# Pinned program order for the fast FFN loop's Scalar and Vector work, with the gating product of each trip moved into the weight-split stream

A Trainium2 kernel in Tile, reviewed for correctness before it was run.

## The reference

~~~python
import math
import jax, jax.numpy as jnp
from jax import lax
import numpy as np
D_MODEL = 1024
BATCH = 1
SEQ = 512
DEPTH = 2
HG_HEADS = 4
HG_DK = 128
HG_DV = 128
HG_WIDTH = HG_HEADS * HG_DK
HG_CHUNK = 64
AT_HEADS = 8
AT_KV_HEADS = 2
AT_HEAD_DIM = 64
AT_WIDTH = AT_HEADS * AT_HEAD_DIM
AT_KV_WIDTH = AT_KV_HEADS * AT_HEAD_DIM
WINDOW = 128
ATT_BLOCK = 128
N_BRANCH = 2
D_FF = 2816
N_NORMS = 6
EPS = 1e-6
IN_SIZES = (HG_WIDTH, HG_WIDTH, HG_WIDTH, HG_WIDTH,
            AT_WIDTH, AT_KV_WIDTH, AT_KV_WIDTH, D_MODEL, D_MODEL)
D_IN = sum(IN_SIZES)
IN_SPLITS = tuple(int(v) for v in np.cumsum(IN_SIZES)[:-1])
kernel_name = "hybrid_hgrn2_swa_sink_macaron"
def rms_norm(x, gain):
    xf = x.astype(jnp.float32)
    y = xf * lax.rsqrt(jnp.mean(xf * xf, axis=-1, keepdims=True) + EPS)
    return (y * gain.astype(jnp.float32)).astype(x.dtype)
def swiglu(h, w_gate, w_up, w_down):
    return (jax.nn.silu(h @ w_gate) * (h @ w_up)) @ w_down
def alibi_slopes(n_heads):
    idx = jnp.arange(1, n_heads + 1, dtype=jnp.float32)
    return jnp.exp2(-8.0 * idx / n_heads)
def hgrn2_mixer(q, f_logit, i, g_out, lb, head_gain):
    B, S, _ = q.shape
    dt = q.dtype
    nc = S // HG_CHUNK
    lb = lb.astype(jnp.float32)
    z = f_logit.astype(jnp.float32)
    log_f = jnp.logaddexp(jnp.log(lb), jnp.log1p(-lb) + jax.nn.log_sigmoid(z))
    k = (1.0 - lb) * jax.nn.sigmoid(-z)
    qf = jax.nn.silu(q.astype(jnp.float32))
    vf = i.astype(jnp.float32)
    def to_chunks(t, d):
        return t.reshape(B, nc, HG_CHUNK, HG_HEADS, d).transpose(1, 0, 3, 2, 4)
    qc, kc, vc, gc = (to_chunks(qf, HG_DK), to_chunks(k, HG_DK),
                      to_chunks(vf, HG_DV), to_chunks(log_f, HG_DK))
    causal = jnp.tril(jnp.ones((HG_CHUNK, HG_CHUNK), dtype=bool))
    def step(state, inp):
        qb, kb, vb, gb = inp
        G = jnp.cumsum(gb, axis=2)
        o_inter = jnp.einsum('bhtd,bhde->bhte', qb * jnp.exp(G), state)
        diff = G[:, :, :, None, :] - G[:, :, None, :, :]
        decay = jnp.exp(jnp.where(causal[:, :, None], diff, -jnp.inf))
        scores = jnp.einsum('bhtd,bhtsd,bhsd->bhts', qb, decay, kb)
        o = o_inter + jnp.einsum('bhts,bhse->bhte', scores, vb)
        G_last = G[:, :, -1:, :]
        new_state = (jnp.exp(G_last[:, :, 0, :])[..., None] * state
                     + jnp.einsum('bhsd,bhse->bhde', kb * jnp.exp(G_last - G), vb))
        return new_state, o
    state0 = jnp.zeros((B, HG_HEADS, HG_DK, HG_DV), jnp.float32)
    _, o = lax.scan(step, state0, (qc, kc, vc, gc))
    o = o.transpose(1, 0, 3, 2, 4).reshape(B, S, HG_HEADS, HG_DV)
    o = o * lax.rsqrt(jnp.mean(o * o, axis=-1, keepdims=True) + EPS) * head_gain.astype(jnp.float32)
    o = o.reshape(B, S, HG_WIDTH) * jax.nn.silu(g_out.astype(jnp.float32))
    return o.astype(dt)
def swa_sink_attention(q, k, v, sinks):
    B, S, _ = q.shape
    dt = q.dtype
    L = ATT_BLOCK
    nb = S // L
    G = AT_HEADS // AT_KV_HEADS
    qb = q.reshape(B, nb, L, AT_KV_HEADS, G, AT_HEAD_DIM)
    kb = k.reshape(B, nb, L, AT_KV_HEADS, AT_HEAD_DIM)
    vb = v.reshape(B, nb, L, AT_KV_HEADS, AT_HEAD_DIM)
    pad = ((0, 0), (1, 0), (0, 0), (0, 0), (0, 0))
    kk = jnp.concatenate([jnp.pad(kb[:, :-1], pad), kb], axis=2)
    vv = jnp.concatenate([jnp.pad(vb[:, :-1], pad), vb], axis=2)
    s = jnp.einsum('bnqhgd,bnkhd->bnhgqk', qb, kk).astype(jnp.float32) * (AT_HEAD_DIM ** -0.5)
    qi = jnp.arange(L)[:, None] + L
    kj = jnp.arange(2 * L)[None, :]
    dist = qi - kj
    in_window = (dist >= 0) & (dist < WINDOW)
    key_exists = (jnp.arange(nb)[:, None] * L + kj - L) >= 0
    mask = in_window[None] & key_exists[:, None, :]
    slopes = alibi_slopes(AT_HEADS).reshape(AT_KV_HEADS, G)
    s = s - slopes[:, :, None, None] * dist.astype(jnp.float32)
    s = jnp.where(mask[None, :, None, None], s, -jnp.inf)
    sink = jnp.broadcast_to(sinks.astype(jnp.float32).reshape(AT_KV_HEADS, G)[None, None, :, :, None, None],
                            s.shape[:-1] + (1,))
    p = jax.nn.softmax(jnp.concatenate([s, sink], axis=-1), axis=-1)[..., :-1]
    out = jnp.einsum('bnhgqk,bnkhd->bnqhgd', p.astype(dt), vv)
    return out.reshape(B, S, AT_WIDTH)
def setup_inputs(seed: int = 0) -> dict:
    key = jax.random.key(seed)
    ks = jax.random.split(key, 16)
    f32 = jnp.float32
    def w(k, shape, fan_in):
        return jax.random.normal(k, shape, f32) * (fan_in ** -0.5)
    return {
        "x": jax.random.normal(ks[0], (BATCH, SEQ, D_MODEL), f32),
        "norm_gains": 1.0 + 0.1 * jax.random.normal(ks[1], (DEPTH, N_NORMS, D_MODEL), f32),
        "w_ffn1_gate": w(ks[2], (DEPTH, D_MODEL, D_FF), D_MODEL),
        "w_ffn1_up": w(ks[3], (DEPTH, D_MODEL, D_FF), D_MODEL),
        "w_ffn1_down": w(ks[4], (DEPTH, D_FF, D_MODEL), D_FF),
        "w_in": w(ks[5], (DEPTH, D_MODEL, D_IN), D_MODEL),
        "hgrn_lower_bounds": jax.random.normal(ks[6], (DEPTH, HG_WIDTH), f32),
        "hgrn_head_gain": 1.0 + 0.1 * jax.random.normal(ks[7], (DEPTH, HG_DV), f32),
        "attn_sinks": 0.5 * jax.random.normal(ks[8], (DEPTH, AT_HEADS), f32),
        "w_branch_hgrn": w(ks[9], (DEPTH, HG_WIDTH, D_MODEL), HG_WIDTH),
        "w_branch_attn": w(ks[10], (DEPTH, AT_WIDTH, D_MODEL), AT_WIDTH),
        "w_out": w(ks[11], (DEPTH, D_MODEL, D_MODEL), D_MODEL),
        "w_ffn2_gate": w(ks[12], (DEPTH, D_MODEL, D_FF), D_MODEL),
        "w_ffn2_up": w(ks[13], (DEPTH, D_MODEL, D_FF), D_MODEL),
        "w_ffn2_down": w(ks[14], (DEPTH, D_FF, D_MODEL), D_FF),
    }
def reference(x, norm_gains, w_ffn1_gate, w_ffn1_up, w_ffn1_down, w_in, hgrn_lower_bounds,
              hgrn_head_gain, attn_sinks, w_branch_hgrn, w_branch_attn, w_out,
              w_ffn2_gate, w_ffn2_up, w_ffn2_down):
    lb_all = jnp.cumsum(jax.nn.softmax(hgrn_lower_bounds.astype(jnp.float32), axis=0), axis=0)
    lb_all = lb_all - lb_all[0:1]
    for l in range(DEPTH):
        gn = norm_gains[l]
        h = rms_norm(x, gn[0])
        x = x + 0.5 * rms_norm(swiglu(h, w_ffn1_gate[l], w_ffn1_up[l], w_ffn1_down[l]), gn[1])
        h = rms_norm(x, gn[2])
        proj = h @ w_in[l]
        hq, hf, hi, hg, aq, ak, av, gate_a, gate_b = jnp.split(proj, IN_SPLITS, axis=-1)
        y_hg = hgrn2_mixer(hq, hf, hi, hg, lb_all[l], hgrn_head_gain[l]) @ w_branch_hgrn[l]
        y_at = swa_sink_attention(aq, ak, av, attn_sinks[l]) @ w_branch_attn[l]
        mixed = jax.nn.sigmoid(gate_a) * y_hg + jax.nn.sigmoid(gate_b) * y_at
        x = x + rms_norm(mixed @ w_out[l], gn[3])
        h = rms_norm(x, gn[4])
        x = x + 0.5 * rms_norm(swiglu(h, w_ffn2_gate[l], w_ffn2_up[l], w_ffn2_down[l]), gn[5])
    return x
_drawn_inputs = setup_inputs
def setup_inputs(seed=0):
    import zlib
    import numpy as np
    out = dict(_drawn_inputs(seed))
    spreads = {}
    factors = {'attn_sinks': 3.018}
    for name, (base, spread) in spreads.items():
        noise = np.random.default_rng([zlib.crc32(name.encode()), seed]).standard_normal(out[name].shape)
        drawn = base * np.exp(spread * noise) if base else spread * noise
        out[name] = __import__('jax').numpy.asarray(drawn.astype(out[name].dtype))
    for name, factor in factors.items():
        out[name] = (out[name] * factor).astype(out[name].dtype)
    return out
~~~

## The kernel before

This version passed the check below.

Parts that the change does not touch are left out, as marked.

~~~python
from contextlib import ExitStack
import concourse.bass as bass
import concourse.tile as tile
from concourse import mybir
from concourse._compat import with_exitstack
F32 = mybir.dt.float32
F32R = mybir.dt.float32r
I32 = mybir.dt.int32
AF = mybir.ActivationFunctionType
ALU = mybir.AluOpType
AX = mybir.AxisListType
PSUM = bass.MemoryType.PSUM
P = 128
D = 1024
S = 512
DEPTH = 2
KT = D // P
TT = S // P
D_FF = 2816
FT = D_FF // P
H = 4
NH = 8
HD = 64
EPS = 1e-6
LEVELS = (1, 2, 4, 8, 16, 32, 64)
MASKS = [(m, n) for b in LEVELS[:-1:2] for m, n in ((b, b), (2 * b, 2 * b), (2 * b, b))] + [(64, 64)]
SLOTS = 61
WAIT = dict(
    first=0.0, spread=2300.0, squares=1700.0, lay=34500.0, laid=770.0, normed=7600.0, final=2600.0,
    head=2600.0, level=5000.0, last=3400.0, chunks=2600.0, blocks=350.0, norm=2370.0, gate=8000.0,
    values=1200.0, scores=2000.0, exp=9000.0, shares=4500.0, turn=1900.0, turned=3000.0, rest=1200.0, lent=4200.0, apart=4000.0, block=2000.0, pair=4000.0, att0=1260.0, att1=12300.0,
)
W32, WS, AHEAD, TAIL, PLAIN, FIRST, EARLY, LATE = 4, 6, 3, 4, 4, 7, 4, 8
TURN = 0
LEAD = 8
ORDER = ("p1", "p6", "p2", "p7", "p5", "p4", "p3")
DMAS = ()
HEADS = (0, 4, 1, 5, 2, 6, 3, 7)
@with_exitstack
def trunk(ctx: ExitStack, tc: tile.TileContext, xin, wall, gains, lbT, hgain, sinks, c_dist, c_mask, c_ident, out):
    nc = tc.nc
    cp = ctx.enter_context(tc.tile_pool(name="cp", bufs=1))
    sb = ctx.enter_context(tc.tile_pool(name="sb", bufs=1))
    ps = ctx.enter_context(tc.tile_pool(name="ps", bufs=1, space=PSUM))
    dr = ctx.enter_context(tc.tile_pool(name="dr", bufs=1, space=bass.MemoryType.DRAM))
# ... lines 46 to 54 left out
    def big(dt=F32, shape=None):
        return sb.tile(shape or [P, S], dt, tag="s", name=nm("s"), bufs=SLOTS)
    def small(shape, tag, bufs=4, dt=F32):
        return sb.tile(shape, dt, tag=tag, name=nm(tag), bufs=bufs)
    def acc():
        return ps.tile([P, S], F32, tag="acc", name=nm("acc"), bufs=5)
    def aux():
        return ps.tile([P, S], F32, tag="aux", name=nm("aux"), bufs=3)
    def const(shape, name, dt=F32):
        return cp.tile(shape, dt, tag=name, name=name)
# ... lines 65 to 97 left out
            order.t += max(n / 2.4, 27.0) * (2 if lhsT.shape[1] == 64 and n < 256 else 4)
        else:
            order.t += max(n / 2.4, 107.0)
    def transpose(o, src):
        nc.tensor.transpose(o, src, ident)
        order.t += 107.0
    g_sb = const([P, DEPTH, 6, KT], "g_sb")
    nc.scalar.dma_start(g_sb, gains)
    xs = [big() for _ in range(KT)]
    nc.sync.dma_start(xs[0], xin[:, 0, :])
    x_d = dr.tile([TT, 2, P, S], F32, name="x_d")
    rows_d = dr.tile([DEPTH * 6 * KT, P], F32, name="rows_d")
    ones = const([P, P], "ones")
    nc.vector.memset(ones, 1.0)
    eps_t = const([P, 1], "eps_t")
    nc.vector.memset(eps_t, EPS)
    p = aux()
    for _ in range(15):
        mm(p[:, :P], ones, ones, True, True)
    pin = tc.keep_in_program_order
    class Item:
        def __init__(self, kind, u, left=8):
            self.kind, self.u, self.left = kind, u, left
    class Stream:
        def __init__(self):
            self.n, self.wall = 0, 0
            self.items = []
            self.raw, self.dma = {}, 0
            self.done, self.flight = 0, 0
            self.cur, self.c = 0, 0
            self.src = {}
            self.pinned = False
            self.most = AHEAD
            self.side, self.freed = {}, 0
        def plain(self, n, kind="u"):
            self.items += [Item(kind, self.n + i) for i in range(n)]
            for i in range(n):
                self.src.setdefault(self.n + i, self.wall + i)
            self.n += n
            self.wall += n
        def pairs(self, n):
            for _ in range(n):
                self.items += [Item("a", self.n), Item("b", self.n), Item("c", self.n), Item("d", self.n, 4)]
                for i in range(2):
                    self.src.setdefault(self.n + i, self.wall + i)
                self.n += 2
                self.wall += 2
        def gates(self):
            u, v, h = self.n, self.wall, (slice(0, D // 2), slice(D // 2, D))
            self.src[u + 1] = [(h[0], wall[v + 1][:, h[1]]), (h[1], wall[v + 2][:, h[0]])]
            self.src[u + 2] = [(h[0], wall[v + 1][:, h[0]]), (h[1], wall[v + 2][:, h[1]])]
            self.pairs(1)
            self.plain(1)
        def rows(self, kt, fast):
            u0 = self.wall
            def pieces(j, h):
                b = [(4 * h + i) * kt + 2 * j for i in range(4)]
                return [(slice(i * 2 * P, (i + 1) * 2 * P), wall[u0 + n // 8][:, n % 8 * P : (n % 8 + 2) * P]) for i, n in enumerate(b)]
            def unit(j, h):
                c = 2 * j * P
                self.src[self.n] = [(None, wall[u0 + 4 * h : u0 + 4 * h + 4, :, c : c + 2 * P].rearrange("u p c -> p u c"))] if kt == 8 else pieces(j, h)
                self.plain(1)
            j0, later = LEAD // 2 if fast else 0, []
            if fast:
                for j in range(j0):
                    unit(j, 0)
                u = self.n
# ... lines 165 to 184 left out
        def load(self, upto):
            while self.dma < min(upto, self.n):
                w = sb.tile([P, D], F32, tag="w32", name=nm("w32"), bufs=W32)
# ... lines 188 to 203 left out
        def quarter(self, it):
            self.load(it.base + 4)
            q, h = it.q, (slice(0, S), slice(S, D))
            if it.kind in ("p1", "p2", "p5", "p4"):
                w = [self.raw[it.u][:, c] for c in h]
                if it.kind == "p4":
                    for c in range(2):
                        pin(nc.vector.tensor_tensor(w[c], w[c], self.t2[q][c], op=ALU.add))
            elif it.kind == "p6":
                t = sb.tile([P, D], F32, tag="tt", name=nm("tt"), bufs=2)
                self.t2[q] = w = [t[:, c] for c in h]
                for c in range(2):
                    t1 = self.raw[it.u][:, h[c]]
                    pin(nc.vector.tensor_tensor(t1, t1, self.b12[q][c], op=ALU.subtract))
                    pin(nc.vector.tensor_tensor(w[c], t1, self.b22[q][c], op=ALU.subtract))
            elif it.kind == "p3":
                w = self.b22[q]
            elif it.kind == "p7":
                w = self.b12[q]
                for c in range(2):
                    pin(nc.vector.tensor_tensor(w[c], w[c], self.b22[q][c], op=ALU.add))
            it.hi = sb.tile([P, D], F32R, tag="whi", name=nm("whi"), bufs=WS)
            it.lo = sb.tile([P, D], F32R, tag="wlo", name=nm("wlo"), bufs=WS)
            for c in range(2):
                nc.scalar.copy(it.hi[:, h[c]], w[c])
                if it.kind in DMAS:
                    nc.scalar.mul(it.lo[:, h[c]], w[c], -1.0)
                    nc.gpsimd.dma_start(it.lo[:, h[c]].bitcast(F32), w[c], accum_op=ALU.add)
                else:
                    nc.vector.tensor_tensor(it.lo[:, h[c]], w[c], it.hi[:, h[c]].bitcast(F32), op=ALU.subtract)
            self.done += 1
            self.flight += 1
            if it.kind in ("p5", "p4"):
                self.raw.pop(it.u)
                self.freed += 1
                self.load(self.freed + W32)
        def split(self):
            it = self.items[self.done]
            if it.kind[0] == "p":
                return self.quarter(it)
            u, last = it.u, it.kind in "uvd"
            self.load(u + (1 if it.kind in "uv" else 2))
            it.hi = sb.tile([P, D], F32R, tag="whi", name=nm("whi"), bufs=WS)
            it.lo = sb.tile([P, D], F32R, tag="wlo", name=nm("wlo"), bufs=WS)
            w, h = self.raw[u], (slice(0, D // 2), slice(D // 2, D))
            cols = (slice(0, D),)
            if it.kind == "u" and u == 0:
                cols = h
            if it.kind in "bcd":
                v = self.raw[u + 1]
            if it.kind == "b":
                self.t13 = sb.tile([P, D], F32, tag="tt", name=nm("tt"), bufs=2)
                pin(nc.vector.tensor_tensor(self.t13[:, h[0]], w[:, h[0]], v[:, h[0]], op=ALU.add))
                pin(nc.vector.tensor_tensor(self.t13[:, h[1]], v[:, h[0]], v[:, h[1]], op=ALU.add))
                w = self.t13
            elif it.kind == "c":
                t = sb.tile([P, D], F32, tag="tt", name=nm("tt"), bufs=2)
                pin(nc.vector.tensor_tensor(t[:, h[0]], self.t13[:, h[0]], v[:, h[1]], op=ALU.add))
                pin(nc.vector.tensor_tensor(t[:, h[1]], t[:, h[0]], w[:, h[1]], op=ALU.add))
                w = t
            elif it.kind == "d":
                w = v
                cols = h[1:]
            for c in cols:
                i = nc.scalar.copy(it.hi[:, c], w[:, c])
                if u < 3 or self.pinned:
                    pin(i)
                if it.kind in "vad":
                    nc.scalar.mul(it.lo[:, c], w[:, c], -1.0)
                    nc.gpsimd.dma_start(it.lo[:, c].bitcast(F32), w[:, c], accum_op=ALU.add)
                else:
                    nc.vector.tensor_tensor(it.lo[:, c], w[:, c], it.hi[:, c].bitcast(F32), op=ALU.subtract)
            self.done += 1
            self.flight += 1
            if last:
                nu = u + (1 if it.kind in "uv" else 2)
                for i in range(u, nu):
                    self.raw.pop(i)
                    self.freed += 1
                self.load(self.freed + W32)
        def ahead(self):
            while self.done < min(len(self.items), self.cur + 1 + self.most) and self.flight < WS:
                self.split()
        def need(self, i):
            self.ahead()
            while self.done <= i:
                assert self.flight < WS
                self.split()
            return self.items[i]
        def next(self, n=1, uses=1):
            c = self.c
            assert c + n <= 8
            it = self.need(self.cur)
            it.left += n * (uses - 1)
            self.c = (c + n) % 8
            if self.c == 0:
                self.cur += 1
            return it, n, it.hi[:, c * P : (c + n) * P], it.lo[:, c * P : (c + n) * P]
        def whole(self):
            assert self.c == 0
            it = self.need(self.cur)
            self.cur += 1
            return it
        def block(self, it, c):
            return it, 1, it.hi[:, c * P : (c + 1) * P], it.lo[:, c * P : (c + 1) * P]
        def used(self, b):
            b[0].left -= b[1]
            if b[0].left == 0:
                self.flight -= 1
            self.ahead()
    ws = Stream()
    def mm3(o, st, mv, start, stop):
        mm(o, st[0], mv[0], start, False)
        mm(o, st[0], mv[1], False, False)
        mm(o, st[1], mv[0], False, stop)
    def wmm(o, b, mv, start, stop, poll=True):
        mm3(o, b[2:], mv, start, stop)
        ws.used(b)
        if poll:
            order.poll()
    def cut(pair, c):
        return pair[0][:, c], pair[1][:, c]
    def split(src, scale=None, to=None):
        hi, lo = to or (big(F32R), big(F32R))
        if scale is None:
            nc.scalar.copy(hi, src)
            nc.vector.tensor_tensor(lo, src, hi.bitcast(F32), op=ALU.subtract)
        else:
            nc.scalar.activation(out=hi, in_=src, func=AF.Copy, scale=scale)
            nc.vector.scalar_tensor_tensor(lo, src, scale, hi.bitcast(F32), op0=ALU.mult, op1=ALU.subtract)
        return hi, lo
    def split_dma(src, to=None):
        hi, lo = to or (big(F32R), big(F32R))
        nc.scalar.copy(hi, src)
        nc.scalar.mul(lo, src, -1.0)
        nc.gpsimd.dma_start(lo.bitcast(F32), src, accum_op=ALU.add)
        return hi, lo
    HALF = (slice(0, S // 2), slice(S // 2, S))
    WHOLE = slice(0, S)
    class Squares:
        def __init__(self):
            self.sum = None
        def add(self, src, c=WHOLE, first=False):
            if self.sum is None:
                self.sum = big()
            if first:
                nc.scalar.activation(out=self.sum[:, c], in_=src, func=AF.Square)
            else:
                sq = big()
                nc.scalar.activation(out=sq[:, c], in_=src, func=AF.Square)
                nc.vector.tensor_tensor(self.sum[:, c], self.sum[:, c], sq[:, c], op=ALU.add)
    def rstd(sq, box, wait):
        n = sq.shape[-1] // P
        c = aux()
        for tt in range(n):
            mm(c[:, tt : tt + 1], sq[:, tt * P : (tt + 1) * P], ones[:, 0:1], True, True)
        rc = small([P, TT], "rc", 6)
        dg = big(F32, [P, TT, P])
        with tc.high_priority(offset=int(WAIT["first"])):
            nc.scalar.activation(out=rc[:, :n], in_=c[:, :n], func=AF.Sqrt, bias=eps_t, scale=1.0 / D)
            nc.vector.reciprocal(rc[:, :n], rc[:, :n])
            nc.vector.tensor_tensor(
                dg[:, :n, :], ident.unsqueeze(1).to_broadcast([P, n, P]),
                rc[:, :n].unsqueeze(2).to_broadcast([P, n, P]), op=ALU.mult,
            )
        yield WAIT[wait]
        b = aux()
        mm(b[:, : n * P], ones, dg[:, :n, :].rearrange("p a b -> p (a b)"), True, True)
        box.append(b)
    def quarter_sums(a11, a12, a21, a22, flip=False):
        s, t = big(F32, [P, 2, S // 2]), big(F32, [P, 2, S // 2])
        nc.vector.tensor_tensor(s[:, 0, :], a22, a21, op=ALU.subtract)
        nc.vector.scalar_tensor_tensor(s[:, 1, :], s[:, 0, :], -1.0, a11, op0=ALU.mult, op1=ALU.subtract)
        if flip:
            nc.vector.tensor_tensor(t[:, 0, :], s[:, 1, :], a12, op=ALU.add)
            nc.vector.tensor_tensor(t[:, 1, :], a21, a11, op=ALU.subtract)
        else:
            nc.vector.scalar_tensor_tensor(t[:, 0, :], s[:, 1, :], -1.0, a12, op0=ALU.mult, op1=ALU.subtract)
            nc.vector.tensor_tensor(t[:, 1, :], a11, a21, op=ALU.subtract)
        return s, t
    def pair_split(v, how=split):
# ... lines 385 to 391 left out
    class First(Quarters):
        def __init__(self):
# ... lines 394 to 396 left out
            self.rb = None
            self.laid = False
            self.x124 = []
            self.x56, self.x37 = [], []
        def add(self, m):
            self.h.append((big(F32R), big(F32R)))
            g = g_sb[:, 0, 0, m : m + 1]
            hi, lo = self.h[m]
            pin(nc.scalar.activation(out=hi, in_=xs[m], func=AF.Copy, scale=g))
            nc.vector.scalar_tensor_tensor(lo, xs[m], g, hi.bitcast(F32), op0=ALU.mult, op1=ALU.subtract)
            self.have = [m + 1, m + 1]
        def square(self, m):
            self.sq.add(xs[m], WHOLE, m == 0)
        def finish(self):
# ... lines 411 to 413 left out
            rb = big()
            nc.scalar.copy(rb, box[0])
            self.rb = rb
        def lay(self):
            for t in range(TT):
                for h in range(2):
# ... lines 420 to 422 left out
                    x = big()
                    (nc.vector.tensor_copy if h else nc.scalar.copy)(x, p)
                    nc.sync.dma_start(x_d[t, h], x)
                    yield WAIT["laid"]
            self.laid = True
        def sums(self):
            k = len(self.x56)
# ... lines 430 to 443 left out
    class Pre(Quarters):
# ... lines 445 to 451 left out
        def sums(self):
            k = len(self.x56)
            a = []
            for hi, lo in (self.h[k], self.h[k + 4]):
                f = big()
                nc.vector.tensor_tensor(f, hi.bitcast(F32), lo.bitcast(F32), op=ALU.add)
                a.append([f[:, c] for c in HALF])
            for x, v in zip((self.x56, self.x37), quarter_sums(a[0][0], a[1][0], a[0][1], a[1][1])):
# ... lines 460 to 462 left out
        def turn(self, half, get):
            c = HALF[half]
            for kp in range(KT // 2):
# ... lines 466 to 470 left out
                for i in range(2):
                    k = 2 * kp + i
                    if half == 0:
                        self.h.append((big(F32R), big(F32R)))
                    pin(nc.scalar.activation(
                        out=self.h[k][0][:, c], in_=p[:, i * 256 : (i + 1) * 256], func=AF.Copy,
                        scale=g_sb[:, self.l, self.n, k : k + 1],
                    ))
                for i in range(2):
                    k = 2 * kp + i
                    nc.vector.scalar_tensor_tensor(
                        self.h[k][1][:, c], p[:, i * 256 : (i + 1) * 256], g_sb[:, self.l, self.n, k : k + 1],
                        self.h[k][0][:, c].bitcast(F32), op0=ALU.mult, op1=ALU.subtract,
                    )
                self.have[half] += 2
    def squares(v, o):
        junk = big()
        pin(nc.scalar.activation(out=junk, in_=v, func=AF.Square, accum_out=o))
    def root(ss, n):
        t = small([P, 2], "rt", 8)
        nc.vector.tensor_scalar(t[:, 0:1], ss[:, 0:1], 1.0 / n, EPS, op0=ALU.mult, op1=ALU.add)
        pin(nc.scalar.activation(out=t[:, 1:2], in_=ss[:, 1:2], func=AF.Sqrt, bias=t[:, 0:1], scale=1.0 / n))
        nc.vector.reciprocal(t[:, 1:2], t[:, 1:2])
        return t[:, 1:2]
    class Late(Quarters):
# ... lines 496 to 498 left out
        def sums(self):
# ... lines 500 to 502 left out
            self.x1.append(split(a[0], to=(x[:, 0, :], x[:, 1, :])))
            s, t = quarter_sums(a[0], a[2], a[1], a[3], True)
            self.x56.append(pair_split(s))
            self.t.append(t)
# ... lines 507 to 513 left out
    def down(src, kt, l, n, nxt, fast):
# ... lines 515 to 527 left out
        def fetch():
            g = sb.tile([P, D], F32, tag="tt", name=nm("grow"), bufs=2)
# ... lines 530 to 562 left out
        warm = small([P, 1], "warm", 2)
        pin(nc.scalar.activation(out=warm, in_=src[last[0]][0][:, :1].bitcast(F32), func=AF.Sqrt, bias=eps_t, scale=0.0))
        left = [TT]
        ss = [small([P, 2], "ss2", 12) for _ in range(TT)]
# ... lines 567 to 574 left out
        def leave(t):
            yield WAIT["final"]
            for h in range(2):
# ... lines 578 to 580 left out
                o = big(F32, [P, 4, P])
                (nc.scalar.copy if h else nc.vector.tensor_copy)(o, p.rearrange("p (k t) -> p k t", k=4))
                nc.sync.dma_start(out[:, 4 * h : 4 * h + 4, t * P : (t + 1) * P], o)
            left[0] -= 1
# ... lines 585 to 625 left out
    def quarters(late, y):
        def product(n, o, start, stop=True):
            its = [ws.whole(), ws.whole()]
            for k in range(4):
                for t in range(2):
                    st = cut(late.operand(n)[k], slice(t * P, (t + 1) * P))
                    it = its[k // 2]
                    mv = [w.rearrange("p (m two c) -> p m two c", two=2, c=P)[:, :, k % 2, :] for w in (it.hi, it.lo)]
                    mm3(o[t], st, mv, start and k == 0, stop and k == 3)
                    ws.used((it, 1))
# ... lines 636 to 643 left out
        late.more(2)
        p = product(1, two(acc), True)
        p1, u2, u3, c12, c22 = (two(big) for _ in range(5))
        for t in range(2):
            nc.scalar.copy(p1[t], p[t])
        late.more(4)
        add(u2, product(6, two(aux), True), p1)
        product(2, [y[t][0] for t in (0, 1)], False, False)
        add(u3, product(7, two(acc), True), u2)
        p = product(5, two(aux), True)
        add(c12, p, u2)
        add(c22, p, u3)
        product(4, [y[t][0] for t in (2, 3)], False, False)
        for t in range(TT):
            y[t][1] = aux() if t > 1 else acc()
        product(3, [y[t][1] for t in (0, 1)], True, False)
        return [[(p1, u3)[t // 2][t % 2], (c12, c22)[t // 2][t % 2]] for t in range(TT)]
    def quad(pre, halves):
        o = [acc() for _ in range(4)]
        blocks = {}
        ws.pinned = halves
        for half in (0, 1) if halves else (None,):
            c = WHOLE if half is None else HALF[half]
            for k in range(KT):
                order.until(lambda: pre.have[half or 0] > k)
                for j in range(4):
                    if (k, j) not in blocks:
                        blocks[k, j] = ws.next(uses=2 if halves else 1)
                    wmm(o[j][:, c], blocks[k, j], cut(pre.h[k], c), k == 0, k == KT - 1)
            ws.pinned = False
        return o
    def project(pre, get=acc):
        o = get()
        for k in range(KT):
            wmm(o, ws.next(), pre.h[k], k == 0, k == KT - 1)
        return o
    def project_tok(pre):
        o = [acc() for _ in range(TT)]
        for k in range(KT):
            b = ws.next(4, TT)
            for tt in range(TT):
                mm3(o[tt], cut(pre.h[k], slice(tt * P, (tt + 1) * P)), b[2:], k == 0, k == KT - 1)
                ws.used(b)
                order.poll()
        return o
    H2 = S // 2
    def sevenths(pre, between=lambda: None):
        def product(o, it, c, n):
            x = pre.operand(n)
            for k in range(4):
                wmm(o, ws.block(it, c + k), x[k], k == 0, k == 3)
        p1, p26, p57, p43 = acc()[:, :H2], acc(), acc(), aux()
        s, v = big()[:, :H2], big(F32, [P, 2, H2])
        m = sb.tile([P, 4, H2], F32, tag="m", name=nm("m"), bufs=1)
        w = ws.whole()
        product(p1, w, 0, 1)
        nc.scalar.copy(s, p1)
        product(p26[:, :H2], w, 4, 2)
        between()
        w = ws.whole()
        product(p57[:, :H2], w, 0, 5)
        product(p57[:, H2:], w, 4, 7)
        c = ws.whole()
        product(p26[:, H2:], c, 0, 6)
        pairs = [p.rearrange("p (i t) -> p i t", i=2) for p in (p26, p57, p43)]
        nc.vector.tensor_tensor(m[:, 0:4:2, :], pairs[0], s.unsqueeze(1).to_broadcast([P, 2, H2]), op=ALU.add)
        nc.vector.tensor_tensor(v, pairs[1], m[:, 2:3, :].to_broadcast([P, 2, H2]), op=ALU.add)
        product(p43[:, :H2], c, 4, 4)
        product(p43[:, H2:], ws.whole(), 4, 3)
        nc.vector.tensor_tensor(m[:, 3, :], p57[:, :H2], v[:, 1, :], op=ALU.add)
        nc.vector.tensor_tensor(m[:, 1:3, :], pairs[2], v[:, ::-1, :], op=ALU.add)
        return m
    def fast(pre, a, start):
        def early():
            if j == FT - 1:
                for i in range(EARLY):
                    a[i] = split(a[i])
        ws.most = AHEAD + 1
        for j in range(start, FT):
            m = sevenths(pre, early)
            z = big(F32, [P, 2, H2])
            nc.scalar.activation(out=m[:, 0:2, :], in_=m[:, 0:2, :], func=AF.Silu)
            nc.vector.scalar_tensor_tensor(z, m[:, 0:2, :], -1.0, m[:, 2:4, :], op0=ALU.mult, op1=ALU.mult)
            a.append(z.rearrange("p i t -> p (i t)"))
        ws.most = AHEAD
    def ffn(l, n, pre, nxt, halves=True):
        a = []
        def gated(og, ou):
            z, u = big(), big()
            if first:
                pin(nc.vector.tensor_tensor(z, og, pre.rb, op=ALU.mult))
                nc.scalar.activation(out=z, in_=z, func=AF.Silu)
                nc.vector.tensor_tensor(u, ou, pre.rb, op=ALU.mult)
                nc.vector.tensor_tensor(u, u, z, op=ALU.mult)
            else:
                nc.scalar.activation(out=z, in_=og, func=AF.Silu)
                pin(nc.vector.tensor_tensor(u, ou, z, op=ALU.mult))
            a.append(u)
        first = isinstance(pre, First)
        o = quad(pre, halves)
        if first:
            o.append(project(pre))
            o.append(project(pre, aux))
            order.until(lambda: pre.rb is not None)
        if not first:
            pre.sums()
            pre.sums()
        for j in range(2):
            gated(o[2 * j], o[2 * j + 1])
        if first:
            gated(o[4], o[5])
            for j in range(3, FIRST):
                if j > 3:
                    order.until(lambda: pre.laid)
                    pre.sums()
                if j == 4:
                    pre.sums()
                gated(project(pre), project(pre))
            fast(pre, a, FIRST)
        else:
# ... lines 764 to 766 left out
            fast(pre, a, PLAIN)
        return down(a, FT, l, n + 1, nxt, True)
    class Scores:
        def __init__(self, q, f, kz):
# ... lines 771 to 784 left out
        def place(self, b, m, g):
            nc.vector.copy_predicated(
                self.own.rearrange("p c (n two b) -> p c n two b", two=2, b=b)[:, :, :, 1, :],
                mask[:, m, :].rearrange("p (n b) -> p n b", b=b).unsqueeze(1).to_broadcast([P, TT, 32 // b, b]),
                self.dense(self.lv[:, :, g * 32 : g * 32 + 32], b),
            )
        def queries(self, b):
            qw, pv = self.halves(self.qa, b)[1], self.prod.rearrange("p (n two) -> p n two", two=2)
            nc.vector.tensor_tensor(qw, qw, pv[:, :, 0:1].to_broadcast([P, S // (2 * b), b]), op=ALU.mult)
        def keys(self, b):
            n = S // (2 * b)
            kv, pv = self.halves(self.kz, b)[0], self.prod.rearrange("p (n two) -> p n two", two=2)
            nc.vector.tensor_tensor(kv, kv, pv[:, :, 1:2].to_broadcast([P, n, b]), op=ALU.mult)
            nxt = self.pr[:, self.off : self.off + n]
            nc.vector.tensor_tensor(nxt, pv[:, :, 0], pv[:, :, 1], op=ALU.mult)
            self.prod, self.off = nxt, self.off + n
        def before(self, b):
            self.mv = mv = sb.tile([P, 2 * TT, 96], F32, tag="tt", name=nm("mv"), bufs=2)
            nc.scalar.copy(self.dense(mv[:, :, :32], b), self.odd(b))
            self.queries(b)
            nc.scalar.copy(self.dense(mv[:, :, 32:64], 2 * b), self.odd(2 * b))
            way = self.prod.rearrange("p (x n four) -> p x n four", x=2 * TT, four=4)[:, :, :, 1:2]
            nc.vector.tensor_tensor(
                self.dense(mv[:, :, 64:96], 2 * b), self.odd(2 * b), way.to_broadcast([P, 2 * TT, 16 // b, 2 * b]), op=ALU.mult
            )
        def products(self, p0):
            self.lv = aux()[:, : TT * 96].rearrange("p (c t) -> p c t", t=96)
            for c in range(TT):
                for o, w, src in ((p0, 64, self.q), (self.lv, 96, None)):
                    if o is None:
                        continue
                    for h in range(2):
                        r, x = slice(64 * h, 64 * h + 64), 2 * c + h
                        rhs = self.mv[:, x, :] if src is None else src[:, x * 64 : x * 64 + 64]
                        mm(o[r, c, :], self.kz[:, x * 64 : x * 64 + 64], rhs, True, True)
        def after(self, b, i, p0):
            self.keys(b)
            self.queries(2 * b)
            self.keys(2 * b)
            if p0 is not None:
                nc.vector.tensor_tensor(self.own, p0, half_ident.unsqueeze(1).to_broadcast([P, TT, 64]), op=ALU.mult)
            for g in range(3):
                self.place(2 * b if g else b, 3 * i + g, g)
    def recurrence_scores(heads, box):
# ... lines 829 to 844 left out
        for n, h in enumerate(hs):
            for c in range(TT):
                mm(lv[:, n, c, :], h.kz[:, c * P : c * P + b], h.qa[:, c * P + b : (c + 1) * P], True, True)
        for n, h in enumerate(hs):
            h.queries(b)
            h.keys(b)
            nc.scalar.copy(h.sd[:b, :, :b], h.sd[:b, :, b:])
            nc.scalar.copy(h.sd[:b, :, b:], lv[:, n])
        yield WAIT["last"]
        p1 = aux()
        for n, h in enumerate(hs):
            for i, (s, t) in enumerate(((0, 1), (2, 3))):
                mm(p1[:, (2 * n + i) * P : (2 * n + i + 1) * P], h.kz[:, s * P : (s + 1) * P], h.qa[:, t * P : (t + 1) * P], True, True)
        for n, h in enumerate(hs):
            h.s1 = big(F32, [P, 2, P])
            for s, t in ((0, 1), (2, 3)):
                ks, qt = h.kz[:, s * P : (s + 1) * P], h.qa[:, t * P : (t + 1) * P]
                nc.vector.tensor_scalar(ks, ks, h.prod[:, t : t + 1], None, op0=ALU.mult)
                nc.vector.tensor_scalar(qt, qt, h.prod[:, s : s + 1], None, op0=ALU.mult)
            nc.scalar.copy(h.s1, p1[:, 2 * n * P : 2 * (n + 1) * P].rearrange("p (c t) -> p c t", c=2))
        yield WAIT["chunks"]
        for h in hs:
            h.s2 = big(F32, [P, 2, 2 * P])
            p2 = aux()
            for s in range(2):
                mm(p2[:, s * 256 : (s + 1) * 256], h.kz[:, s * P : (s + 1) * P], h.qa[:, 256:512], True, True)
            nc.scalar.copy(h.s2, p2.rearrange("p (c t) -> p c t", c=2))
        def block(h, s, t):
            if s == t:
# ... lines 874 to 879 left out
    def mixer(l, pre, nxt):
        vs, gs = [], []
        oa = [None] * H
        def head(ph, pq, i):
            f, k, q, th = big(), big(), big(), big()
            nc.scalar.activation(out=f, in_=ph, func=AF.Sigmoid)
            nc.scalar.activation(out=k, in_=ph, func=AF.Sigmoid, scale=-1.0)
            nc.scalar.activation(out=th, in_=pq, func=AF.Sigmoid)
            nc.vector.tensor_scalar(f, f, oml[:, l, i : i + 1], lb[:, l, i : i + 1], op0=ALU.mult, op1=ALU.add)
            nc.vector.tensor_scalar(k, k, oml[:, l, i : i + 1], None, op0=ALU.mult)
            nc.vector.tensor_tensor(q, pq, th, op=ALU.mult)
            return q, f, k
        def outputs(i, block):
# ... lines 893 to 897 left out
            sq = big()
            nc.scalar.activation(out=sq, in_=po, func=AF.Square)
            ss = small([P, TT], "ss")
            nc.vector.tensor_reduce(ss, sq.rearrange("p (t d) -> p t d", t=TT), axis=AX.X, op=ALU.add)
            nc.scalar.activation(out=ss, in_=ss, func=AF.Sqrt, bias=eps_t, scale=1.0 / P)
            nc.vector.reciprocal(ss, ss)
            o = big(F32, [P, TT, P])
            nc.vector.tensor_tensor(o, pov, ss.unsqueeze(2).to_broadcast([P, TT, P]), op=ALU.mult)
            yield WAIT["norm"]
            while len(gs) < TT:
                yield 500.0
            for t in range(TT):
                nc.vector.tensor_tensor(o[:, t, :], o[:, t, :], gs[t][:, i * P : (i + 1) * P], op=ALU.mult)
            yield WAIT["gate"]
            pt = aux()
            for t in range(TT):
                transpose(pt[:, t * P : (t + 1) * P], o[:, t, :])
            oa[i] = split(pt)
        def run(i, heads):
# ... lines 917 to 923 left out
            for n in range(2):
                order.spawn(outputs(i + n, box[n]), n * WAIT["apart"])
        o = quad(pre, True)
        order.spawn(run(0, [head(o[2 * i], o[2 * i + 1], i) for i in range(2)]))
        kS = split(project(pre))
        qS = [split(project(pre), HD**-0.5) for _ in range(4)]
        vT = big()
        nc.scalar.copy(vT, project(pre))
        va = big()
        bhi = [big(F32R) for _ in range(4)]
        blo = [big(F32R) for _ in range(4)]
        left = [TT]
        def values():
            yield WAIT["values"]
            vp = aux()
            for tt in range(TT):
                transpose(vp[:, tt * P : (tt + 1) * P], vT[:, tt * P : (tt + 1) * P])
            nc.scalar.copy(va, vp)
        def attend(n):
            K = 256 if n else P
# ... lines 944 to 947 left out
            for j in range(2):
                pe = [aux() for _ in range(2)]
                for h in range(2):
                    for e in range(2):
                        r = slice(e * HD, (e + 1) * HD)
                        o, i, kc = pe[e][:, h * 256 : h * 256 + K], 2 * j + h, slice(k0, k0 + K)
                        mm3(o, [t[r, qc] for t in qS[i]], [t[r, kc] for t in kS], True, True)
                for e in range(2):
                    s = sc[j, e] = big(F32, [P, 2, 256])
# ... lines 957 to 968 left out
            es = small([P, NH], "es")
            nc.vector.tensor_tensor(es, sink[:, l, :], mxs, op=ALU.subtract)
            nc.scalar.activation(out=es, in_=es, func=AF.Exp)
            den = small([P, NH], "den")
            for (j, e), s in sc.items():
                for h in range(2):
                    i = 4 * j + 2 * h + e
                    nc.scalar.activation(
                        out=s[:, h, :K], in_=s[:, h, :K], func=AF.Exp, bias=neg[:, i : i + 1], accum_out=den[:, i : i + 1]
                    )
            yield WAIT["exp"]
# ... lines 980 to 1202 left out
def kernel(**inputs):
# ... lines 1204 to 1208 left out
    args = {
        k: nc.dram_tensor(k, a.shape, mybir.dt.from_np(a.dtype), kind="ExternalInput").ap() for k, a in arrays.items()
    }
    out = nc.dram_tensor("y", (P, KT, S), F32, kind="ExternalOutput").ap()
# ... lines 1213 to 1218 left out
~~~

## The change

The fast FFN path (`fast`/`sevenths`) should run its Scalar and Vector instructions in a fixed order, so that weight splits and output combinations interleave predictably. A `tight` flag makes `hold` pin these instructions while the loop runs. The gating product of trip j is no longer issued right after its Silu. It is kept as a closure and issued beside a later weight split (kind "b"), so that VectorE does not stall on ScalarE's Silu; further `product()` calls flush whatever is left.

~~~diff
--- before.py
+++ after.py
@@ -127,8 +127,9 @@
             self.cur, self.c = 0, 0
             self.src = {}
             self.pinned = False
             self.most = AHEAD
+            self.tight, self.gate = False, None
             self.side, self.freed = {}, 0
         def plain(self, n, kind="u"):
             self.items += [Item(kind, self.n + i) for i in range(n)]
             for i in range(n):
@@ -236,8 +237,15 @@
             if it.kind in ("p5", "p4"):
                 self.raw.pop(it.u)
                 self.freed += 1
                 self.load(self.freed + W32)
+        def hold(self, i):
+            if self.tight:
+                pin(i)
+        def product(self):
+            if self.gate:
+                self.gate()
+                self.gate = None
         def split(self):
             it = self.items[self.done]
             if it.kind[0] == "p":
                 return self.quarter(it)
@@ -255,8 +263,9 @@
                 self.t13 = sb.tile([P, D], F32, tag="tt", name=nm("tt"), bufs=2)
                 pin(nc.vector.tensor_tensor(self.t13[:, h[0]], w[:, h[0]], v[:, h[0]], op=ALU.add))
                 pin(nc.vector.tensor_tensor(self.t13[:, h[1]], v[:, h[0]], v[:, h[1]], op=ALU.add))
                 w = self.t13
+                self.product()
             elif it.kind == "c":
                 t = sb.tile([P, D], F32, tag="tt", name=nm("tt"), bufs=2)
                 pin(nc.vector.tensor_tensor(t[:, h[0]], self.t13[:, h[0]], v[:, h[1]], op=ALU.add))
                 pin(nc.vector.tensor_tensor(t[:, h[1]], t[:, h[0]], w[:, h[1]], op=ALU.add))
@@ -265,15 +274,15 @@
                 w = v
                 cols = h[1:]
             for c in cols:
                 i = nc.scalar.copy(it.hi[:, c], w[:, c])
-                if u < 3 or self.pinned:
+                if u < 3 or self.pinned or self.tight:
                     pin(i)
                 if it.kind in "vad":
-                    nc.scalar.mul(it.lo[:, c], w[:, c], -1.0)
+                    self.hold(nc.scalar.mul(it.lo[:, c], w[:, c], -1.0))
                     nc.gpsimd.dma_start(it.lo[:, c].bitcast(F32), w[:, c], accum_op=ALU.add)
                 else:
-                    nc.vector.tensor_tensor(it.lo[:, c], w[:, c], it.hi[:, c].bitcast(F32), op=ALU.subtract)
+                    self.hold(nc.vector.tensor_tensor(it.lo[:, c], w[:, c], it.hi[:, c].bitcast(F32), op=ALU.subtract))
             self.done += 1
             self.flight += 1
             if last:
                 nu = u + (1 if it.kind in "uv" else 2)
@@ -325,10 +334,10 @@
         return pair[0][:, c], pair[1][:, c]
     def split(src, scale=None, to=None):
         hi, lo = to or (big(F32R), big(F32R))
         if scale is None:
-            nc.scalar.copy(hi, src)
-            nc.vector.tensor_tensor(lo, src, hi.bitcast(F32), op=ALU.subtract)
+            ws.hold(nc.scalar.copy(hi, src))
+            ws.hold(nc.vector.tensor_tensor(lo, src, hi.bitcast(F32), op=ALU.subtract))
         else:
             nc.scalar.activation(out=hi, in_=src, func=AF.Copy, scale=scale)
             nc.vector.scalar_tensor_tensor(lo, src, scale, hi.bitcast(F32), op0=ALU.mult, op1=ALU.subtract)
         return hi, lo
@@ -696,37 +705,42 @@
         s, v = big()[:, :H2], big(F32, [P, 2, H2])
         m = sb.tile([P, 4, H2], F32, tag="m", name=nm("m"), bufs=1)
         w = ws.whole()
         product(p1, w, 0, 1)
-        nc.scalar.copy(s, p1)
+        ws.hold(nc.scalar.copy(s, p1))
         product(p26[:, :H2], w, 4, 2)
         between()
         w = ws.whole()
         product(p57[:, :H2], w, 0, 5)
         product(p57[:, H2:], w, 4, 7)
         c = ws.whole()
         product(p26[:, H2:], c, 0, 6)
         pairs = [p.rearrange("p (i t) -> p i t", i=2) for p in (p26, p57, p43)]
-        nc.vector.tensor_tensor(m[:, 0:4:2, :], pairs[0], s.unsqueeze(1).to_broadcast([P, 2, H2]), op=ALU.add)
-        nc.vector.tensor_tensor(v, pairs[1], m[:, 2:3, :].to_broadcast([P, 2, H2]), op=ALU.add)
+        ws.hold(nc.vector.tensor_tensor(m[:, 0:4:2, :], pairs[0], s.unsqueeze(1).to_broadcast([P, 2, H2]), op=ALU.add))
+        ws.hold(nc.vector.tensor_tensor(v, pairs[1], m[:, 2:3, :].to_broadcast([P, 2, H2]), op=ALU.add))
         product(p43[:, :H2], c, 4, 4)
         product(p43[:, H2:], ws.whole(), 4, 3)
-        nc.vector.tensor_tensor(m[:, 3, :], p57[:, :H2], v[:, 1, :], op=ALU.add)
-        nc.vector.tensor_tensor(m[:, 1:3, :], pairs[2], v[:, ::-1, :], op=ALU.add)
+        ws.hold(nc.vector.tensor_tensor(m[:, 3, :], p57[:, :H2], v[:, 1, :], op=ALU.add))
+        ws.hold(nc.vector.tensor_tensor(m[:, 1:3, :], pairs[2], v[:, ::-1, :], op=ALU.add))
         return m
     def fast(pre, a, start):
         def early():
             if j == FT - 1:
                 for i in range(EARLY):
                     a[i] = split(a[i])
-        ws.most = AHEAD + 1
+        ws.most, ws.tight = AHEAD + 1, True
         for j in range(start, FT):
             m = sevenths(pre, early)
+            ws.product()
             z = big(F32, [P, 2, H2])
-            nc.scalar.activation(out=m[:, 0:2, :], in_=m[:, 0:2, :], func=AF.Silu)
-            nc.vector.scalar_tensor_tensor(z, m[:, 0:2, :], -1.0, m[:, 2:4, :], op0=ALU.mult, op1=ALU.mult)
+            ws.hold(nc.scalar.activation(out=m[:, 0:2, :], in_=m[:, 0:2, :], func=AF.Silu))
+            def gate(m=m, z=z):
+                ws.hold(nc.vector.scalar_tensor_tensor(z, m[:, 0:2, :], -1.0, m[:, 2:4, :], op0=ALU.mult, op1=ALU.mult))
+            ws.gate = gate
+            if j == FT - 1:
+                ws.product()
             a.append(z.rearrange("p i t -> p (i t)"))
-        ws.most = AHEAD
+        ws.most, ws.tight = AHEAD, False
     def ffn(l, n, pre, nxt, halves=True):
         a = []
         def gated(og, ou):
             z, u = big(), big()
~~~

## The check

The check is the build for the chip, then a run in the instruction-level simulator with its race detector on. The run must end, and the outputs must be finite and agree with the reference within bounds. The ways it can end:

A. it passes
B. a data race: two accesses to the same memory (SBUF, PSUM or DRAM) that nothing orders, a PSUM bank conflict among them
C. a semaphore race: a wait that different increments can meet, or an increment or clear that is not ordered with a wait and can change what the wait sees
D. deadlock or hang: instructions wait on each other for ever, whether the build finds the cycle, the simulator stops, or the run times out
E. NaN or inf turns up in an output or on the way
F. wrong values: finite, but they differ from the reference by more than the check allows
G. a read of memory that was never written or still holds another tile's data, or an access out of bounds
H. the build refuses the kernel: no space, an operand or instruction that the hardware rules do not allow, or a check of the builder such as low-precision accumulation
I. the chip stops the program with an error

## The review, before the run

**Least trusted place: tile `m` and the delayed gate.** `m` is allocated in `sevenths` with `bufs=1`. Trip j writes it through four Vector adds, then the Silu rewrites `m[:, 0:2, :]`, and `gate` is its last reader. Trip j+1's `m` gets the slot only once gate(j) has run. Before the change the gate followed the Silu at once, so every reader of m(j) preceded the first write of m(j+1). Now the gate is issued at one of three points:
- the split of a "b" item (`self.product()`);
- the `ws.product()` after `sevenths` returns;
- the explicit flush when `j == FT - 1`.

Gate(j-1) must therefore be issued before `ws.hold(nc.vector.tensor_tensor(m[:, 0:4:2, :], ...))` of trip j.

**Steady trips.** Number the pair items a=4j, b=4j+1, c=4j+2, d=4j+3.
- `ahead` splits while `done < cur + 1 + most` and `flight < WS`, with most=4 and WS=6.
- After `whole()` takes a_j, `cur` is 4j+1. The first `ws.used` sees five items in flight and `done` = 4j+5, so it splits item 4j+5, which is b_{j+1}.
- Gate(j-1) is thus issued after the first `wmm` of `product(p1, w, 0, 1)`, well before m(j) is written. These trips are sound.

**Last trip, j = FT-1 = 21.**
- b_21 was already split during a_20, when it issued gate(19).
- Gate(20) is stored at the end of trip 20, and the explicit flush is skipped there because j is 20.
- In trip 21 the lookahead has passed d_21. The next items belong to `down`: `rows(..., fast)` first adds `LEAD // 2` = 4 plain units of kind "u", then quarter items. Neither kind calls `product()`.
- `between()` runs the outer `split` on activations and does not call it either.
- All four writes of m(21) are therefore issued while gate(20) is pending. Gate(20) comes only from the `ws.product()` after `sevenths`.

**What this does to the order.** `ws.tight` is still True, so both sides are pinned on VectorE: first write of m(21), then gate(20). The m(21) write needs the only "m" slot, which is freed after gate(20). Gate(20) may not pass the m(21) write. That is a cycle. `hold` forbids the scheduler to hoist the gate. The first FFN (`fast(pre, a, FIRST)`) already meets it, and so does every later FFN. A slot cycle is found at build, before any simulation.

**Checked and found safe**
- `whi`/`wlo`, 6 slots: item n+5 is split after item n's first `wmm`. Its slot was item n-1's, whose matmuls are all issued earlier. Pinning the copies adds no cycle.
- `tt`, 2 slots: `t13` is written at b and last read in the c split. The gate inside b comes after both `t13` adds and does not use this tag.
- PSUM: three `acc` tiles per trip over 5 slots, and one `aux` over 3. The readers (`s` copy, `m` and `v` adds) stay in their old order. No new cross-engine pair touches a bank.
- Scalar order in steady trips: the Silu of j-1 is pinned before the hi copy of b_{j+1}, and gate(j-1) needs only that Silu.
- Closure binding: `def gate(m=m, z=z)` captures this trip's tiles.
- `z`: `a.append` stores the view before the write, but its first reader as an operand comes in `early` or `down`. `early` reads only `a[0..3]`, written long before.
- `ws.gate` cannot be overwritten while pending, because `ws.product()` precedes the assignment.
- Numerics, shapes and dtypes: the arithmetic is unchanged.
- Semaphores: none are hand-written; the accumulating DMAs are unchanged.

The remaining doubt is whether `keep_in_program_order` is a hard order between pinned instructions of one engine. Its name and use say it is.

Chances: A 9%, B 1%, C 1%, D 83%, E 1%, F 1%, G 2%, H 2%, I 0%.

Forecast: D

## The result

The version deadlocked.

~~~text
DeadlockException: Deadlock detected!
Tile m_467_2710 (needed by I-2839, InstTensorTensor from kernel.py::718) is waiting for a slot of tag 'm' of pool 'sb' (bufs=1); all of that tag's slots are held by m_446_2573.
Tile w32_576_3209 (needed by I-3210, InstDMACopy from kernel.py::192) is waiting for a slot of tag 'w32' of pool 'sb' (bufs=4); all of that tag's slots are held by w32_459_2686, w32_470_2718, w32_489_2792, w32_492_2825.
If the tiles on a line above must be live at the same time, raise bufs= for their tag or give some of them another tag.
  line 1227, in kernel: with tile.TileContext(nc) as tc:
~~~

## The repair

A later version passed the same check. Against the failing version:

~~~diff
--- before.py
+++ after.py
@@ -697,46 +697,46 @@
         return o
     H2 = S // 2
     def sevenths(pre, between=lambda: None):
         def product(o, it, c, n):
             x = pre.operand(n)
             for k in range(4):
                 wmm(o, ws.block(it, c + k), x[k], k == 0, k == 3)
         p1, p26, p57, p43 = acc()[:, :H2], acc(), acc(), aux()
         s, v = big()[:, :H2], big(F32, [P, 2, H2])
-        m = sb.tile([P, 4, H2], F32, tag="m", name=nm("m"), bufs=1)
         w = ws.whole()
         product(p1, w, 0, 1)
         ws.hold(nc.scalar.copy(s, p1))
         product(p26[:, :H2], w, 4, 2)
         between()
         w = ws.whole()
         product(p57[:, :H2], w, 0, 5)
         product(p57[:, H2:], w, 4, 7)
         c = ws.whole()
         product(p26[:, H2:], c, 0, 6)
+        ws.product()
+        m = sb.tile([P, 4, H2], F32, tag="m", name=nm("m"), bufs=1)
         pairs = [p.rearrange("p (i t) -> p i t", i=2) for p in (p26, p57, p43)]
         ws.hold(nc.vector.tensor_tensor(m[:, 0:4:2, :], pairs[0], s.unsqueeze(1).to_broadcast([P, 2, H2]), op=ALU.add))
         ws.hold(nc.vector.tensor_tensor(v, pairs[1], m[:, 2:3, :].to_broadcast([P, 2, H2]), op=ALU.add))
         product(p43[:, :H2], c, 4, 4)
         product(p43[:, H2:], ws.whole(), 4, 3)
         ws.hold(nc.vector.tensor_tensor(m[:, 3, :], p57[:, :H2], v[:, 1, :], op=ALU.add))
         ws.hold(nc.vector.tensor_tensor(m[:, 1:3, :], pairs[2], v[:, ::-1, :], op=ALU.add))
         return m
     def fast(pre, a, start):
         def early():
             if j == FT - 1:
                 for i in range(EARLY):
                     a[i] = split(a[i])
         ws.most, ws.tight = AHEAD + 1, True
         for j in range(start, FT):
             m = sevenths(pre, early)
-            ws.product()
             z = big(F32, [P, 2, H2])
             ws.hold(nc.scalar.activation(out=m[:, 0:2, :], in_=m[:, 0:2, :], func=AF.Silu))
             def gate(m=m, z=z):
                 ws.hold(nc.vector.scalar_tensor_tensor(z, m[:, 0:2, :], -1.0, m[:, 2:4, :], op0=ALU.mult, op1=ALU.mult))
             ws.gate = gate
             if j == FT - 1:
                 ws.product()
             a.append(z.rearrange("p i t -> p (i t)"))
         ws.most, ws.tight = AHEAD, False
~~~

## Which parts matter

Each of these was run through the same check:

- only the part of the repair at lines 717 to 717 (from `pairs = [p.rearrange("p (i t) -> p i t", i=2) for p in (p26, p57, p43)`) of the failing version: passed the check
- only the part of the repair at lines 733 to 733 (from `ws.product()`) of the failing version: was refused by the build ("  line 1226, in kernel: with tile.TileContext(nc) as tc:")

## Why

The fault lies in two things together: the `bufs=1` of tag "m", which the earlier version also had, and the delayed gate; the pins that `hold` adds while `ws.tight` is True also hold the gate back.

`fast` now stores the gating product as a closure, `ws.gate = gate`. It is issued by a later "b" split, by `ws.product()` after `sevenths`, or by the flush under `if j == FT - 1:`. The gate is the last reader of its trip's `m`.

In a steady trip, the first `wmm` after the first `w = ws.whole()` splits the next trip's "b" item. The previous gate is therefore issued before the new `m` is written.

FT is 2816 // 128 = 22, so the last trip is 21. `b_21` is split in trip 20, where it issues gate(19). No further "b" item is split before `sevenths` returns in trip 21, and the trip-20 flush is skipped because `j` is not 21. Gate(20) is left to the `ws.product()` after `sevenths` in trip 21, behind all three writes that `sevenths` makes to m(21).

The tile names confirm the trip. Count from m_446:
- b takes 447 to 449 (`whi`, `wlo`, `tt`) and c takes 450 to 452.
- d takes 453 and 454, and its two frees load w32_455 and w32_456.
- The next item takes 457 and 458. A plain "u" then frees one raw tile and loads w32_459, a name that the message prints.
- `z` is 460. The next trip's four PSUM tiles, `s` and `v` are 461 to 466, so `m` is 467.
- A second "u" takes 468 and 469 and loads w32_470, also printed.

With an "a" item after d there would be no w32_459, and the next `m` would be 466. So m_446 is m(20) and m_467 is m(21) of one `fast` call.

In code order the holder m_446 comes first. Next comes the first write of m_467, the add at line 718, which is I-2839. Gate(20), the last reader of m_446, follows at line 733. The line 718 write waits for the slot of m_446. That slot is released only after gate(20), and gate(20) is pinned behind the line 718 write. The scheduler finds the cycle on leaving `TileContext`.

The `w32` line of the message is a consequence. The passing version leaves that tag alone.

**The repair.** The part at line 717 passed on its own. It adds `ws.product()` and a `tile()` call for `m` before `pairs`. The `ws.product()` puts gate(20) ahead of the m(21) write in the pinned order, and gate(20) needs only trip 20's tiles and its Silu. This is a cure: it removes the cycle and does not loosen the check.

A tile takes its slot at its first write, so by the code the moved `tile()` call should not matter. No run separates the two added lines. Deleting the original `tile()` line is not needed, since the line 717 part passed without it.

Removing line 733 alone was refused. The printed text gives no reason. By the code, `ws.gate = gate` in trip 21 would then overwrite gate(20), and z(20) would never be written. In the full repair, line 733 would be a no-op, so its removal is tidying.

**Not settled.** Whether the version would build with the late gate but without the pins was not run. The definition of `keep_in_program_order` is not printed. The message does not say which `fast` call it stopped in, and whether the other calls would deadlock too was not run.

## On a chip

The build stops before any program exists, so nothing reaches a chip. If the same order were emitted with a real wait on the slot, VectorE would very likely hang (not run): the Trainium skill's "PSUM — Partial Sum Buffer" says the VectorE queue is strict FIFO, so gate(20) could not pass the write that waits for it. The Trainium skill's "Debugging Trainium Hangs" lists an unsatisfiable set of dependencies among the usual causes of a hang.

## The review in hindsight

The review was right, in both the letter and the mechanism. It did not stop at the steady trips, where the "b" split issues the gate early enough. It followed the lookahead into the last trip: "The next items belong to `down`", none of which calls `product()`. From there it derived the order "first write of m(21), then gate(20)" on a tag with one slot and with both sides pinned. The message names that pair of tiles, and the name count places them at trips 20 and 21. Its count of four writes is one too many: the add at line 719 writes `v`, so three of the four adds write `m`. The order it derived does not depend on that count.

Its claim that the first FFN "already meets it, and so does every later FFN" goes further than the run shows, since the build stops at one deadlock. Its remaining doubt was whether the pin is a hard order. The printed code gives only the name and uses of `keep_in_program_order`.

## What to carry to other kernels

When the last reader of a tile is deferred and issued from somewhere else, find for every trip, the last above all, which line issues it, and compare that line with the next write of the same tag. With `bufs=1`, a deferred reader pinned behind the next tile's first write on the same engine is a slot cycle. If the deferral depends on lookahead items of one kind, check what happens when those items run out. Flush the pending reader before the tile's first write, as the part at line 717 does; moving the `tile()` call alone should not help, since the slot is taken at the first write.
